# A change to a kernel

A Trainium2 kernel in raw Bass. Each change is traced through the code before it is run; then its result is given, and at the end why.

## The inputs

From the reference program:

~~~python
D_MODEL = 1024
BATCH = 1
SEQ = 256
DEPTH = 2
N_A_LAYERS = DEPTH // 2
N_B_LAYERS = DEPTH - N_A_LAYERS
N_DENSE = (DEPTH + 1) // 2
N_MOE = DEPTH // 2
HGRN_HEADS = 8
HGRN_HEAD_DIM = D_MODEL // HGRN_HEADS
HGRN_CHUNK = 64
NSA_HEADS = 16
NSA_KV_HEADS = 4
NSA_HPG = NSA_HEADS // NSA_KV_HEADS
NSA_HEAD_DIM = D_MODEL // NSA_HEADS
N_BRANCH = 3
CMP_BLOCK = 32
CMP_STRIDE = 16
CMP_HIDDEN = 256
SLC_BLOCK = 64
SLC_TOP = 16
WINDOW = 512
Q_BLOCK = 128
REL_BUCKETS = 32
REL_MAX_DIST = 2048
FFN_DIM = 2816
N_EXPERTS = 8
TOP_K = 2
EXPERT_DIM = 3584
NORM_EPS = 1e-6
NEG_INF = -1e30
FORCE_BONUS = 1e4
kernel_name = "hybrid_hgrn2_nsa_yoco_moe"
_drawn_inputs = setup_inputs
def setup_inputs(seed: int = 0) -> dict:
    key = jax.random.key(seed)
    ks = jax.random.split(key, 32)
    f32 = jnp.float32
    H, dh, G = NSA_HEADS, NSA_HEAD_DIM, NSA_KV_HEADS
    def nrm(k, shape, fan_in):
        return jax.random.normal(k, shape, f32) * fan_in ** -0.5
    def gain(k, shape):
        return 1.0 + 0.02 * jax.random.normal(k, shape, f32)
    return {
        'x': jax.random.normal(ks[0], (BATCH, SEQ, D_MODEL), f32),
        'norm_mix_g': gain(ks[1], (DEPTH, D_MODEL)),
        'norm_ffn_g': gain(ks[2], (DEPTH, D_MODEL)),
        'a_w_in': nrm(ks[3], (N_A_LAYERS, D_MODEL, 4 * D_MODEL), D_MODEL),
        'a_w_out': nrm(ks[4], (N_A_LAYERS, D_MODEL, D_MODEL), D_MODEL),
        'a_onorm_g': gain(ks[5], (N_A_LAYERS, HGRN_HEAD_DIM)),
        'lb_param': 0.1 * jax.random.normal(ks[6], (DEPTH, D_MODEL), f32),
        'kv_norm_g': gain(ks[7], (D_MODEL,)),
        'w_kv': nrm(ks[8], (D_MODEL, N_BRANCH * 2 * G * dh), D_MODEL),
        'k_norm_g': gain(ks[9], (N_BRANCH, dh)),
        'cmp_pos_k': 0.02 * jax.random.normal(ks[10], (CMP_BLOCK, dh), f32),
        'cmp_w1_k': nrm(ks[11], (CMP_BLOCK * dh, CMP_HIDDEN), CMP_BLOCK * dh),
        'cmp_w2_k': nrm(ks[12], (CMP_HIDDEN, dh), CMP_HIDDEN),
        'cmp_pos_v': 0.02 * jax.random.normal(ks[13], (CMP_BLOCK, dh), f32),
        'cmp_w1_v': nrm(ks[14], (CMP_BLOCK * dh, CMP_HIDDEN), CMP_BLOCK * dh),
        'cmp_w2_v': nrm(ks[15], (CMP_HIDDEN, dh), CMP_HIDDEN),
        'b_w_in': nrm(ks[16], (N_B_LAYERS, D_MODEL, H * dh + N_BRANCH * H), D_MODEL),
        'b_w_out': nrm(ks[17], (N_B_LAYERS, H * dh, D_MODEL), H * dh),
        'b_qnorm_g': gain(ks[18], (N_B_LAYERS, dh)),
        'rel_bias': 0.2 * jax.random.normal(ks[19], (REL_BUCKETS, H), f32),
        'ffn_w_gu': nrm(ks[20], (N_DENSE, D_MODEL, 2 * FFN_DIM), D_MODEL),
        'ffn_w_down': nrm(ks[21], (N_DENSE, FFN_DIM, D_MODEL), FFN_DIM),
        'moe_router': nrm(ks[22], (N_MOE, D_MODEL, N_EXPERTS), D_MODEL),
        'moe_w_gu': nrm(ks[23], (N_MOE, N_EXPERTS, D_MODEL, 2 * EXPERT_DIM), D_MODEL),
        'moe_w_down': nrm(ks[24], (N_MOE, N_EXPERTS, EXPERT_DIM, D_MODEL), EXPERT_DIM),
    }
def setup_inputs(seed=0):
    import zlib
    import numpy as np
    out = dict(_drawn_inputs(seed))
    spreads = {}
    factors = {'kv_norm_g': 5.87,
     'k_norm_g': 4.062,
     'cmp_pos_k': 22.76,
     'cmp_pos_v': 35.645,
     'b_qnorm_g': 3.703}
    for name, (base, spread) in spreads.items():
        noise = np.random.default_rng([zlib.crc32(name.encode()), seed]).standard_normal(out[name].shape)
        drawn = base * np.exp(spread * noise) if base else spread * noise
        out[name] = __import__('jax').numpy.asarray(drawn.astype(out[name].dtype))
    for name, factor in factors.items():
        out[name] = (out[name] * factor).astype(out[name].dtype)
    return out
~~~

## The kernel

This version passes the check below. Parts that the changes do not touch are left out, as marked.

~~~python
import math
from contextlib import ExitStack
import numpy as np
import concourse.bass as bass
from concourse import mybir
F32 = mybir.dt.float32
F32R = mybir.dt.float32r
I32 = mybir.dt.int32
U32 = mybir.dt.uint32
ALU = mybir.AluOpType
ACT = mybir.ActivationFunctionType
AX = mybir.AxisListType
P = 128
D = 1024
KC = D // P
T = 256
TT = T // P
BANKS = 8
RING, SLOT = 6, 2048
PAIRS = 3
HEADS_A = 8
CH = 32
NCH = T // CH
PER_TILE = NCH // TT
MID = CH // 2 - 1
FFN = 2816
FK = FFN // P
HB, G, HP, DH = 16, 4, 4, 64
ORDER = tuple(reversed(range(TT)))
CMP, STRIDE, HID = 32, 16, 256
NCMP = T // STRIDE - 1
ROWS_C = HB // 2 * NCMP
BUCKETS, MAXDIST = 32, 2048
# ... lines 34 to 40 stand in the diff
TURNS = -(-T // TILE)
ITEMS = 16
assert E + 2 * T // TILE < ITEMS and TURNS == 3
GROUPS = TILE // 32
WIDE = 1792
TILES = ED // WIDE
QUARTER = WIDE // 4
ROWS_DN = WIDE // P
# ... lines 49 to 55 stand in the diff
ITEM += tile_chunks("up", 1) + tile_chunks("dn", 0, range(KC // 2, KC)) + tile_chunks("dn", 1)
PER_ITEM = len(ITEM)
LAG = 4
KEPT = 6
PARTS, HI_AT, LO_AT = 4, 8, 16
assert PER_ITEM % DEEP == 0
# ... lines 62 to 69 left out
def constants():
# ... lines 71 to 83 left out
    c["own"] = p[:, None] // NCMP == np.arange(HB // 2)[None, :]
    c["seen"] = (p[:, None] + P * np.arange(TT)[None, :]) >= CMP - 1
    return {k: v.astype(np.float32) for k, v in c.items()}
def layout(c):
    at, out = 0, {}
    for k, v in c.items():
        out[k] = (at, v.shape[1])
        at += v.shape[1]
    return out, at
# ... lines 93 to 97 left out
    return win
ROW_MIX, ROW_FFN, ROW_KV, ROW_LB = 0, 2 * KC, 4 * KC, 5 * KC
ROW_O, ROW_Q, ROW_K, ROW_POS = 7 * KC, 7 * KC + 1, 7 * KC + 2, 7 * KC + 5
ROWS = ROW_POS + 2 * CMP * DH // P
def turned_with(u):
    return u - u % 2 if ORDER[u // HB] == 0 else u
def job_table():
    used, jobs, turn = [0] * BANKS, {}, [0]
    def job(name, bank=None, among=range(BANKS)):
        if bank is None:
            bank = among[turn[0] % len(among)]
            turn[0] += 1
        jobs[name] = (bank, used[bank])
        used[bank] += 1
# ... lines 112 to 124 left out
        for tt in range(TT):
# ... lines 126 to 131 left out
    for tt in range(TT):
# ... lines 133 to 149 left out
    for br in (1, 2):
# ... lines 151 to 157 left out
        job(("qsum", b))
    job(("hid",), 2)
    job(("hidT",), 3)
# ... lines 161 to 171 stand in the diff
        job(("OT", n), 5 + n % 2)
    turn[0] = 0
    for b in range(4):
# ... lines 175 to 193 left out
def stream_table():
# ... lines 195 to 204 left out
    raw, pair, slots, pairs = {}, {}, [0] * RING, [0] * PAIRS
    for n, name in enumerate(names):
        raw[name] = (n % RING, slots[n % RING])
        slots[n % RING] += 1
        if name[0] != "w1":
            m = sum(pairs) % PAIRS
# ... lines 211 to 213 left out
def trunk(nc, ins, out):
    J, JBASE, JTURN, JPER = job_table()
    HALVES, RAW, RAW_BASE, PAIR, PAIR_BASE = stream_table()
    CPOS, CWIDTH = layout(constants())
    ctx = ExitStack()
    with ctx:
        def sb(name, shape, dt=F32):
# ... lines 221 to 223 left out
        ring = sb("ring", [P, RING, SLOT])
        with nc.sbuf_tensor("more", [P, 2 * PAIRS, SLOT], F32) as more:
            pass
        w_hi = sb("w_hi", [P, PAIRS, SLOT], F32R)
        w_lo = sb("w_lo", [P, PAIRS, SLOT], F32R)
        with nc.sbuf_tensor("between", [P, 2, KC * T], F32) as between:
# ... lines 230 to 232 left out
        with nc.sbuf_tensor("silu_g", [P, KC, T], F32) as silu_g:
# ... lines 234 to 236 left out
        xn = sb("xn", [P, KC, T])
# ... lines 238 to 247 left out
        with nc.sbuf_tensor("o_hi", [P, KC * T], F32R) as o_hi:
            with nc.sbuf_tensor("o_gap", [P, KC * T], F32):
                with nc.sbuf_tensor("o_lo", [P, KC * T], F32R) as o_lo:
                    pass
        arena = sb("arena", [P, AR])
        ps = ctx.enter_context(nc.psum_tensor("ps", [P, BANKS, 512], F32))
# ... lines 254 to 256 left out
        def K(name):
            at, n = CPOS[name]
            return const[:, at:at + n]
        def area(at, *shape, parts=P):
            n = int(np.prod(shape))
            assert at + n <= AR, (at, n)
            v = arena[0:parts, at:at + n]
            if len(shape) == 1:
                return v
            letters = "abcd"[:len(shape)]
            return v.rearrange(f"p ({' '.join(letters)}) -> p {' '.join(letters)}",
                               **{x: s for x, s in zip(letters[1:], shape[1:])})
        x_in = area(0, TT, D)
        rows = area(2048, P)
        x_sq = area(2176, D)
        x_unit = area(3200, TT, D)
# ... lines 273 to 277 left out
        VA = area(12288, TT, D)
        GA = silu_g[:, :, :].rearrange("p (a k) t -> p a (k t)", a=TT)
# ... lines 280 to 288 left out
        def state(g, a):
            if STATE_AT[g, a] is None:
                return xn[:, 2 * g - 2:2 * g, :].rearrange("p a t -> p (a t)").rearrange("p (h e) -> p h e", e=P)
# ... lines 292 to 296 left out
        biasrow = area(6400, 2 * T, parts=HB)
        OT = xn
        QT = area(0, KC, T)
# ... lines 300 to 305 left out
        BD = area(9088, HB, T)
        VB = area(13664, 2, TT, G * DH)
        GH, GHV = area(14688, 2, G * NCMP), area(13184, 2, HB * NCMP)
        KCT = area(14928, G * NCMP)
        KCZ = area(14988, G, 2, NCMP)
        VCZ = between[0:ROWS_C, 0, KC * T - HB // 2 * P:KC * T].rearrange("p (j n) -> p j n", j=HB // 2)
        gates = area(15244, TT, 3 * HB)
        GB = xn[:, KC - 1, :]
        BOTH = 64 + G * NCMP
        qsq = silu_g
        ksq = [silu_g[:, 4 + 2 * br:6 + 2 * br, :] for br in range(2)]
        kcsq = area(8192, G * NCMP)
        LB = area(4096, KEPT, 2, T)
        PTB = between[:, 1, :].rearrange("p (u n) -> p u n", u=4)
        PC = area(8512, TT, HB, NCMP)
        PCS = area(7168, 3, TT * HB)
        RM = area(7296, TT * HB, 2)
        RS = area(7360, TT * HB, 2)
        RW = area(7424, TT * HB, 2)
        PCT = area(7488, TT, 2, P, parts=ROWS_C)
        acc = area(2048, TT, D)
        x_rows, item_x = area(0, TT, D), area(8000, GROUPS, PIECE)
        squares = area(4096, 4, 512)
        tok_ssq, tok_rstd, tok_part = area(11122, 2, TT), area(11126, TT), area(11128, TT)
        XT = area(8768, GROUPS, KC, 32)
        SU = area(4096, GROUPS, QUARTER)
        HT = [between[:, j, 0:GROUPS * QUARTER].rearrange("p (a b t) -> p a b t", a=GROUPS, t=32) for j in range(TILES)]
# ... lines 333 to 339 stand in the diff
        row_f = area(7488, TT, 2)
        row_at = area(7492, TT, 2).bitcast(U32)
        third_row, row_turn = area(7512, E), area(7520, TT, E)
        row_gap, row_later = area(7504, TT, 1), area(7506, TT, 1)
# ... lines 344 to 358 left out
        bank_free = [sem(f"bank_free{b}") for b in range(BANKS)]
        slot_ready = [sem(f"slot_ready{s}") for s in range(RING)]
# ... lines 361 to 366 left out
        hi_ready = [sem(f"hi_ready{m}") for m in range(PAIRS)]
        lo_ready = [sem(f"lo_ready{m}") for m in range(PAIRS)]
        half_used, w1_used = sem("half_used"), sem("w1_used")
        x_hi_ready, x_lo_ready, hid_hi, hid_lo = sem("x_hi_ready"), sem("x_lo_ready"), sem("hid_hi"), sem("hid_lo")
# ... lines 371 to 385 left out
        gelu_ready, sq_b, rs_b, norm_b, gates_ready = [sem(n) for n in ("gelu_ready", "sq_b", "rs_b", "norm_b", "gates_ready")]
        pc_shift, pc_exp, pc_ready = sem("pc_shift"), sem("pc_exp"), sem("pc_ready")
        row_max, exp_done, weight_ready, p_ready, pv_done = [sem(n) for n in ("row_max", "exp_done", "weight_ready", "p_ready", "pv_done")]
# ... lines 389 to 394 left out
        more_ready = [sem(f"more_ready{s}") for s in range(DEEP - RING)]
        chunk_used, hidden_turned, x_turned = sem("chunk_used"), sem("hidden_turned"), sem("x_turned")
        stored = sem("stored")
        def free_bank(eng, job):
            b, k = J[job]
            if k:
                eng.wait_ge(bank_free[b], k)
            return b
        def filled(eng, job):
            b, k = J[job]
            eng.wait_ge(bank_full[b], k + 1)
            return b
        def evacuated(eng, job):
            b, k = J[job]
            eng.wait_ge(bank_free[b], k + 1)
        def halves_used(eng, name):
            if name[0] == "dn" and name[1] < FFN // 256 - 1:
                eng.wait_ge(half_used, name[1] + 1)
            elif name[0] == "dn":
# ... lines 414 to 421 left out
        SPLIT = [n for n in HALVES if n in PAIR]
        PAIR_USER = {m: [n for n in SPLIT if PAIR[n][0] == m] for m in range(PAIRS)}
# ... lines 424 to 449 left out
        def refill(make, eng, name):
            n = SPLIT.index(name) + PAIRS
# ... lines 452 to 455 left out
        FIRST_FREE = sorted(range(PAIRS), key=lambda m: SPLIT.index(PAIR_USER[m][-1]))
        def users_done(eng, m):
            halves_used(eng, PAIR_USER[m][-1])
# ... lines 459 to 461 left out
            return w_hi[:, m, :], w_lo[:, m, :]
        def chunk_slot(m):
            s = m % DEEP
# ... lines 465 to 471 stand in the diff
            return v
        CHUNK_AT = {name: m for m, name in enumerate(ITEM)}
        FILLS = {m: (kind, j, GROUPS - 1) for m, (kind, j, q) in enumerate(ITEM) if kind != "dn" and q == KC - 1}
        FILLS[PER_ITEM - 1] = ("y", 1)
        ALONE = [m for m in range(PER_ITEM) if m not in FILLS]
        def item_chunk_used(eng, m, i):
# ... lines 478 to 480 left out
            else:
                eng.wait_ge(chunk_used, ALONE.index(m) + 1 + i * len(ALONE))
        def kept(eng, i):
            eng.wait_ge(rows_free, i + 1)
# ... lines 485 to 491 stand in the diff
                filled(eng, ("OT", u // 8))
            else:
                eng.wait_ge(pv_done, u - u // 8 + 1)
        block = ctx.enter_context(nc.Block())
        @block.sync
        def _(sp):
            for tt in range(TT):
                sp.dma_start(x_in[:, tt, :], ins["x"][0, P * tt:P * tt + P, :]).then_inc(x_loaded[tt], 16)
# ... lines 500 to 505 left out
            def slot_read(old):
                if old in PAIR:
                    sp.wait_ge(lo_ready[PAIR[old][0]], PAIR[old][1] + 1)
                elif old[1] % 2 == 0:
                    sp.wait_ge(w1_used, 1)
                else:
                    filled(sp, ("hid",))
            def small_loads():
                def row_load(at, src):
                    sp.dma_start(rows[at:at + src.shape[0], 0:src.shape[1]], src).then_inc(rows_loaded, 16)
                sp.dma_start(const[:, 2 * P:CWIDTH], ins["tables"][:, 2 * P:CWIDTH]).then_inc(const_loaded, 16)
# ... lines 517 to 520 left out
                for half in range(2):
                    for at, src in ((ROW_Q, ins["b_qnorm_g"]), (ROW_K, ins["k_norm_g"])):
                        n = src.shape[0]
                        sp.dma_start(rows[at:at + n, DH * half:DH * half + DH], src).then_inc(rows_loaded, 16)
                row_load(ROW_POS, ins["cmp_pos_k"].rearrange("(a b) d -> a (b d)", b=2))
                row_load(ROW_POS + CMP // 2, ins["cmp_pos_v"].rearrange("(a b) d -> a (b d)", b=2))
                sp.dma_start(w_router[:, :, :], ins["moe_router"][0].rearrange("(k p) e -> p k e", p=P)).then_inc(small_loaded, 16)
                sp.dma_start(w_gate[:, :, :], ins["b_w_in"][0].rearrange("(k p) n -> p k n", p=P)[:, :, D:D + 3 * HB]).then_inc(small_loaded, 16)
                for s, n in enumerate(("cmp_w2_k", "cmp_w2_v")):
                    for twice in range(2):
                        sp.dma_start(w2[:, s, :, twice, :], ins[n].rearrange("(k p) d -> p k d", p=P)).then_inc(small_loaded, 16)
                sp.dma_start(tb[0:BUCKETS, :], ins["rel_bias"]).then_inc(small_loaded, 16)
                sp.dma_start(x_gain[:, :], ins["norm_ffn_g"][1].rearrange("(p k) -> p k", k=KC)).then_inc(small_loaded, 16)
            for n, name in enumerate(HALVES):
                s, _k = RAW[name]
                if n == PAIRS:
                    small_loads()
                if n >= RING:
                    old = HALVES[n - RING]
# ... lines 540 to 543 left out
                if kind in which:
                    sp.dma_start(by_cols, columns(w_in, which[kind] * D + 256 * c, 256)).then_inc(slot_ready[s], 16)
                elif kind == "mixA":
                    sp.dma_start(by_cols, columns(w_out_a, 256 * c, 256)).then_inc(slot_ready[s], 16)
                elif kind in ("ga", "up"):
                    at = (FFN if kind == "up" else 0) + 256 * c
                    sp.dma_start(by_cols, columns(gu, at, 256)).then_inc(slot_ready[s], 16)
                elif kind == "dn":
                    sp.dma_start(by_rows, down[256 * c:256 * c + 256, :].rearrange("(k p) n -> p k n", p=P)).then_inc(slot_ready[s], 16)
                elif kind in ("kv0", "k", "v"):
                    at = 512 * c + (256 if kind == "v" else 0) if kind != "kv0" else 256 * c
                    sp.dma_start(by_cols, columns(kv, at, 256)).then_inc(slot_ready[s], 16)
                elif kind == "qB":
                    sp.dma_start(by_cols, columns(w_b, 256 * c, 256)).then_inc(slot_ready[s], 16)
                elif kind == "w1":
                    w1 = ins["cmp_w1_k" if c < 2 else "cmp_w1_v"].rearrange("(a k p) n -> a p k n", a=2, p=P)
                    sp.dma_start(by_cols, w1[c % 2]).then_inc(slot_ready[s], 16)
                else:
                    sp.dma_start(by_cols, columns(w_out_b, 256 * c, 256)).then_inc(slot_ready[s], 16)
            evacuated(sp, ("down", 3))
            for n in range(E + 2 * T // TILE):
                sp.dma_start(item_rows.ap()[n], hT[0:TILE, 0:KC // 2, :].rearrange("p c t -> p (c t)")).then_inc(rows_set, 16)
            e_gu, e_down = ins["moe_w_gu"][0], ins["moe_w_down"][0]
            def load_item(i, e, slot_free):
                w_gu = e_gu[bass.ds(e, 1)].rearrange("o (p k) n -> p (o k) n", p=P)
                w_dn = e_down[bass.ds(e, 1)].rearrange("o (j p r) d -> p (o j) (r d)", j=TILES, p=P)
                for m, (kind, j, q) in enumerate(ITEM):
                    v, ready, _before = chunk_slot(m)
                    slot_free(m, i)
                    if kind == "dn":
                        sp.dma_start(v, w_dn[:, j, WIDE * q:WIDE * q + WIDE]).then_inc(ready, 16)
                    else:
                        at = (ED if kind == "up" else 0) + WIDE * j
                        sp.dma_start(v, w_gu[:, q, at:at + WIDE]).then_inc(ready, 16)
            def after_dense(m, i):
# ... lines 579 to 586 stand in the diff
                n, i = (m - DEEP, i) if m >= DEEP else (m - DEEP + PER_ITEM, i - 1)
                item_chunk_used(sp, n, i)
            load_item(0, 0, after_dense)
            with sp.Fori(1, E) as i:
                load_item(i, i, after_item)
            sp.wait_ge(routed, 1)
            n_items = sp.value_load(route[0:1, ITEMS:ITEMS + 1], min_val=E, max_val=ITEMS - 1)
            with sp.If(n_items > E):
                with sp.Fori(E, n_items) as i:
                    e = sp.value_load(route[0:1, bass.ds(i, 1)], min_val=0, max_val=E - 1)
                    load_item(i, e, after_item)
            for tt in range(TT):
                sp.wait_ge(combined, tt + 1)
                sp.dma_start(out[0, P * tt:P * tt + P, :], acc[:, tt, :]).then_inc(stored, 16)
            sp.wait_ge(stored, 16 * TT)
        @block.gpsimd
        def _(pool):
# ... lines 604 to 619 left out
            def add_squares(s):
                pool.wait_ge(squared, 4 * s)
                pool.tensor_tensor(xn[:, 0:4, :], xn[:, 0:4, :], xn[:, 4:8, :], ALU.add).then_inc(pool_added, 1)
                pool.wait_ge(pool_added, s)
                pool.tensor_tensor(xn[:, 0:2, :], xn[:, 0:2, :], xn[:, 2:4, :], ALU.add).then_inc(squares_added, 1)
# ... lines 625 to 633 left out
            pool.tensor_tensor(w_gate[:, :, :], w_gate[:, :, :], mix_gain.unsqueeze(2).to_broadcast([P, KC, 3 * HB]), ALU.mult).then_inc(gate_folded, 1)
# ... lines 635 to 637 left out
            pool.dma_start(scratch.ap().rearrange("p h x -> h p x"),
                           biasrow[:, 0:row].unsqueeze(1).to_broadcast([HB, COPIES, row])).then_inc(rows_out, 16)
            add_squares(2)
            pool.wait_ge(rows_out, 16)
            for p in range(0, P, COPIES):
                pool.dma_start(BD[p:p + COPIES, :, :], bass.AP(scratch, P - 1 - p, [[HB * row - 1, COPIES], [row, HB], [1, T]])).then_inc(bias_in, 16)
# ... lines 644 to 656 left out
            def by_parity(keys, half, br, r):
                return keys[half, br, :, :].rearrange("p (j r) t -> p r j t", r=2)[:, r, :, :]
            for br in range(2):
                pool.wait_ge(keys_scaled, br + 1)
# ... lines 661 to 667 stand in the diff
            steps = [0]
            def link(ins_):
                steps[0] += 1
                ins_.then_inc(pool_step, 1)
                pool.wait_ge(pool_step, steps[0])
# ... lines 673 to 767 left out
        def _(act):
            steps = [0]
            def link(ins_):
                steps[0] += 1
                ins_.then_inc(act_step, 1)
                act.wait_ge(act_step, steps[0])
# ... lines 774 to 784 left out
            def square_all():
                for b in range(4):
                    act.activation(xn[:, 2 * b:2 * b + 2, :], hT[:, 2 * b:2 * b + 2, :], ACT.Square).then_inc(squared, 1)
            def token_factors(s):
# ... lines 789 to 791 left out
                act.activation(rstd[:, :], ps[:, b, 0:T], ACT.Ln, bias=eps[:, :], scale=1.0 / D).then_inc(bank_free[b], 1)
# ... lines 793 to 936 left out
            for b in range(4):
# ... lines 938 to 940 left out
                act.activation(qsq[:, 2 * b:2 * b + 2, :], QT[:, 2 * b:2 * b + 2, :], ACT.Square).then_inc(query_squared, 1)
# ... lines 942 to 970 left out
            for s in range(len(units) + LAG):
                if s < len(units):
                    w = P * (units[s][0] + 1)
                    for br in range(2):
# ... lines 975 to 979 left out
                        act.activation(v, v, ACT.Exp, bias=RM[:, s, br:br + 1], scale=-1.0, accum_out=RS[:, s, br:br + 1]).then_inc(exp_done, 1)
# ... lines 981 to 987 left out
                if s in CMP_AT:
                    tt = CMP_AT.index(s)
                    act.wait_ge(pc_shift, ORDER.index(tt) + 1)
# ... lines 991 to 1024 left out
            for tt in range(TT):
                act.activation(tok_rstd[:, tt:tt + 1], tok_ssq[:, 1, tt:tt + 1], ACT.Ln, bias=tok_part[:, tt:tt + 1], scale=1.0 / D).then_inc(act_step, 1)
# ... lines 1027 to 1060 left out
        def _(dve):
            steps = [0]
            def link(ins_):
                steps[0] += 1
                ins_.then_inc(dve_step, 1)
                dve.wait_ge(dve_step, steps[0])
# ... lines 1067 to 1079 left out
            for c in range(KC):
# ... lines 1081 to 1084 left out
                if c % 2 == 1:
                    last.then_inc(x_lo_ready, 1)
            def x_lo_of(v):
                x_pieces[0] += 1
                dve.wait_ge(x_hi_ready, x_pieces[0])
                dve.tensor_tensor(x_lo[:, v[0]], v[1], x_hi[:, v[0]].bitcast(F32), ALU.subtract).then_inc(x_lo_ready, 1)
# ... lines 1091 to 1094 left out
            def scaled_lo(gain):
                for b in range(4):
# ... lines 1097 to 1101 left out
                    last.then_inc(x_lo_ready, 1)
# ... lines 1103 to 1139 left out
            def states(tt, a):
                dve.wait_ge(dec_ready, a + 1)
                for c in range(PER_TILE):
# ... lines 1143 to 1147 left out
                    for n in range(4):
                        at = (4 * a + n) * NCH + g
# ... lines 1150 to 1152 left out
            def gated_heads(b):
                a = b // 2
                evacuated(dve, ("g", b))
                for tt in range(TT):
                    k = filled(dve, ("O", tt, a))
                    for h in (2 * b, 2 * b + 1):
                        at = HEADS_A * tt + h
# ... lines 1160 to 1165 left out
            def heads_lo(b):
                x_pieces[0] += 1
                dve.wait_ge(x_hi_ready, x_pieces[0])
                dve.scalar_tensor_tensor(o_lo[:, 512 * b:512 * b + 512], ps[:, 6 + b % 2, :], cols[:, ROW_O:ROW_O + 1],
                                         o_hi[:, 512 * b:512 * b + 512].bitcast(F32), ALU.mult, ALU.subtract).then_inc(x_lo_ready, 1)
# ... lines 1171 to 1201 left out
            def residual(name):
                for b in range(4):
# ... lines 1204 to 1208 left out
                    if name == "mixB" and b == 2:
                        dve.wait_ge(tok_squared, 2)
                        dve.tensor_scalar(tok_part, tok_ssq[:, 0, :], 1.0 / D, EPS, ALU.mult, ALU.add).then_inc(tok_part_ready, 1)
# ... lines 1212 to 1237 left out
            dve.tensor_copy(biasrow, ps[0:HB, k, :]).then_inc(bank_free[k], 1)
# ... lines 1239 to 1247 left out
            for br in (1, 2):
# ... lines 1249 to 1257 left out
                for par in range(2):
                    half = slice(DH * par, DH * par + DH)
                    last = dve.scalar_tensor_tensor(KT[half, br - 1, :, :].rearrange("p (j r) t -> p r j t", r=2)[:, par],
                                                    key_scaled[half, br - 1, :, :], cols[half, ROW_K + br:ROW_K + br + 1],
                                                    ksq[br - 1][half], ALU.mult, ALU.mult)
                last.then_inc(keys_scaled, 1)
            def query_scaled(b):
                k = filled(dve, ("qB", b))
                dve.tensor_tensor(QT[:, 2 * b:2 * b + 2, :], by_token(k), per_token, ALU.mult).then_inc(bank_free[k], 1)
            query_scaled(0)
            refill(make_lo, dve, ("qB", 0))
            for s in range(2):
                dve.wait_ge(shifted, 16 * 8)
                for g in range(G):
                    src = X2[:, s, g, :]
                    src = bass.AP(src.tensor, src.offset, [src.ap[0], [2, CMP // 2], [STRIDE, NCMP]])
                    at = ROW_POS + s * CMP // 2
                    dve.tensor_tensor(RC[:, s, :, NCMP * g:NCMP * g + NCMP], src,
                                      cols[:, at:at + CMP // 2].unsqueeze(2).to_broadcast([P, CMP // 2, NCMP]),
# ... lines 1277 to 1280 left out
            link(dve.tensor_scalar(gates, gates, 1.0, None, ALU.add))
            link(dve.reciprocal(gates, gates))
            link(dve.tensor_scalar(cols[:, ROW_Q:ROW_Q + 1], cols[:, ROW_Q:ROW_Q + 1], DH ** -0.5, None, ALU.mult))
            for b in range(4):
# ... lines 1285 to 1287 left out
                dve.scalar_tensor_tensor(QT[:, v, :], QT[:, v, :], cols[:, ROW_Q:ROW_Q + 1], qsq[:, v, :], ALU.mult, ALU.mult).then_inc(norm_b, 1)
            def biased(s):
                tt, h = units[s]
                w = P * (tt + 1)
                k = filled(dve, ("L", s))
                if s >= KEPT:
                    filled(dve, ("PT", turned_with(s - KEPT)))
                for br in range(2):
                    last = dve.tensor_tensor_reduce(LB[:, s % KEPT, br, 0:w], ps[:, k, w * br:w * br + w], BD[:, h, T - w:T], -1.0, HUGE,
                                                    ALU.add, ALU.min, RM[:, s, br:br + 1])
                    if br == 0:
                        last.then_inc(row_max, 1)
                    else:
                        last.then_inc(bank_free[k], 1)
            dve.wait_ge(bias_in, 16 * P // COPIES)
            for n in range(3):
# ... lines 1304 to 1306 left out
            def cmp_scores(tt):
                pc = PC[:, tt, :, :]
                mx = PCS[:, 0, HB * tt:HB * tt + HB]
# ... lines 1310 to 1313 left out
                k = filled(dve, ("LC", tt))
                dve.tensor_tensor(pc[:, :, 0:reach], ps[:, k, 0:HB * NCMP].rearrange("p (h m) -> p h m", m=NCMP)[:, :, 0:reach],
                                  bass.AP(BD.tensor, BD.offset + ends, [BD.ap[0], [T, HB], [STRIDE, reach]]),
                                  ALU.add).then_inc(bank_free[k], 1)
                evacuated(dve, ("LC", tt))
                link(dve.reduce_max(mx, pc, AX.X))
                dve.tensor_sub(pc, pc, mx.unsqueeze(2).to_broadcast([P, HB, NCMP])).then_inc(pc_shift, 1)
            def cmp_weights(tt):
                pc = PC[:, tt, :, :]
                sm, wt = PCS[:, 1, HB * tt:HB * tt + HB], PCS[:, 2, HB * tt:HB * tt + HB]
                dve.wait_ge(pc_exp, ORDER.index(tt) + 1)
                link(dve.reduce_sum(sm, pc, AX.X))
                link(dve.reciprocal(wt, sm))
# ... lines 1327 to 1333 stand in the diff
                    dve.tensor_copy(PCT[:, tt, :, :], ps[0:ROWS_C, k, 0:T].rearrange("p (a t) -> p a t", a=2)).then_inc(bank_free[k], 1)
                if s == 1:
                    dve.wait_ge(rs_b, 7)
                    evacuated(dve, ("kc",))
                    dve.wait_ge(keys_zero, 1)
                    for par in range(2):
                        half = slice(DH * par, DH * par + DH)
                        last = dve.scalar_tensor_tensor(KCZ[half, :, par, :], KCT[half].rearrange("p (g n) -> p g n", g=G), cols[half, ROW_K:ROW_K + 1],
                                                        kcsq[half].rearrange("p (g n) -> p g n", g=G), ALU.mult, ALU.mult)
                    last.then_inc(norm_b, 1)
                if s == 4:
                    k = filled(dve, ("vc",))
                    wide = [ROWS_C, HB // 2, DH]
# ... lines 1347 to 1352 left out
                    lo_part(dve, ("mixB", 2), s - LO_AT)
                if 2 < s < len(units):
                    biased(s)
                if s in CMP_AT:
# ... lines 1357 to 1372 stand in the diff
            residual("mixB")
            k = filled(dve, ("logits",))
            dve.tensor_copy(lg, ps[:, k, 0:TT * E].rearrange("p (a e) -> p a e", a=TT)).then_inc(bank_free[k], 1)
            evacuated(dve, ("logits",))
# ... lines 1377 to 1386 left out
            dve.tensor_copy(acc[:, 0, 512:D], ps[:, HTOK[1], :]).then_inc(bank_free[HTOK[1]], 1)
# ... lines 1388 to 1407 left out
            dve.reciprocal(tw[:, :, 1:2], tw[:, :, 1:2]).then_inc(top_sig, 1)
# ... lines 1409 to 1446 left out
        def _(pe):
            ident, ones, halves = K("ident"), K("ones"), K("halves")
            def mm(o, w, x, start, stop, **kw):
                return pe.matmul(o, w, x, start=start, stop=stop, **kw)
# ... lines 1451 to 1493 left out
            def project(name, wait_x):
# ... lines 1495 to 1497 left out
                def sweep(weights, part, first, final):
                    for m in range(2):
                        for c in range(KC):
                            if wait_x and m == 0 and c % 2 == 0 and weights is w_hi:
                                pe.wait_ge(x_lo_ready if part else x_hi_ready, x_pieces[0] + c // 2 + 1)
# ... lines 1503 to 1555 left out
            def chunk_scores():
# ... lines 1557 to 1560 left out
                for tt in range(TT):
                    for h in range(HEADS_A):
                        at = CH * (HEADS_A * tt + h)
# ... lines 1564 to 1586 left out
            def heads_turned(b):
                if b >= 2:
                    pe.wait_ge(x_lo_ready, 4 + b - 1)
# ... lines 1590 to 1628 left out
            def down(j):
                pair = pair_ready(pe, ("dn", j))
                pe.wait_ge(hid_lo, j + 1)
                for k in range(2):
                    first, final = j == 0 and k == 0, j == FFN // 256 - 1 and k == 1
                    h = [hid[:, j % 2, part, T * k:T * k + T] for part in range(2)]
                    for m in range(KC):
                        b = J[("down", m // 2)][0]
                        w = [v[:, D * k + P * m:D * k + P * m + P] for v in pair]
# ... lines 1638 to 1642 left out
            for j in range(FFN // 256 + 1):
# ... lines 1644 to 1648 left out
                if j == 1:
                    for n in range(4):
                        free_bank(pe, ("down", n))
# ... lines 1652 to 1654 left out
            b = free_bank(pe, ("biasw",))
            mm(ps[0:HB, b, :], tb[:, :], OH[:, 0:2 * T], True, True).then_inc(bank_full[b], 1)
# ... lines 1657 to 1659 left out
            for br in (1, 2):
# ... lines 1661 to 1663 left out
                b = free_bank(pe, ("ksum", br))
                mm(ps[:, b, :], halves, ksq[br - 1], True, True).then_inc(bank_full[b], 1)
            pe.wait_ge(gate_folded, 1)
            b = free_bank(pe, ("gate",))
# ... lines 1668 to 1672 left out
            for n in range(4):
                pe.wait_ge(query_squared, n + 1)
                b = free_bank(pe, ("qsum", n))
                mm(ps[:, b, :], halves, qsq[:, 2 * n:2 * n + 2, :], True, True).then_inc(bank_full[b], 1)
            def cmp_scores(tt, piece):
                pe.wait_ge(norm_b, 5)
                b = J[("LC", tt)][0] if piece else free_bank(pe, ("LC", tt))
                for j in range(HB // 4 * piece, HB // 4 * piece + HB // 4):
                    last = mm(ps[:, b, 2 * NCMP * j:2 * NCMP * j + 2 * NCMP], QT[:, j, P * tt:P * tt + P],
                              KCZ[:, 2 * j // HP, :, :], True, True)
                if piece:
                    last.then_inc(bank_full[b], 1)
            def scores(u):
                tt, h = units[u]
                w = P * (tt + 1)
                pe.wait_ge(norm_b, h // 4 + 1)
                for n in range(2):
                    free_bank(pe, ("L", u + n))
                for n in range(2):
                    half, b = slice(DH * n, DH * n + DH), J[("L", u + n)][0]
                    mm(ps[:, b, 0:2 * w].rearrange("p (b t) -> p b t", b=2), QT[half, h // 2, P * tt:P * tt + P],
                       KT[half, 0:2, h // HP, 0:w], True, True).then_inc(bank_full[b], 1)
            def cmp_turned(tt):
                pe.wait_ge(pc_ready, ORDER.index(tt) + 1)
                b = free_bank(pe, ("PCT", tt))
                for a in range(2):
                    last = pe.transpose(ps[0:ROWS_C, b, P * a:P * a + P], PC[:, tt, 8 * a:8 * a + 8, :].rearrange("p h n -> p (h n)"), ident)
                last.then_inc(bank_full[b], 1)
            def turned(u):
                tt = units[u][0]
                pe.wait_ge(p_ready, u + 1)
                pe.wait_ge(p2_ready, u + 1)
                b = free_bank(pe, ("PT", u)) if turned_with(u) == u else J[("PT", turned_with(u))][0]
                for br in range(2):
                    for s in range(tt + 1):
                        at = P * ((tt + 1) * br + s) + T * (u - turned_with(u))
                        last = pe.transpose(ps[:, b, at:at + P], LB[:, u % KEPT, br, P * s:P * s + P], ident)
                if tt or u % 2 == 1:
                    last.then_inc(bank_full[b], 1)
            def values(u):
                tt, h = units[u]
                g = h // HP
                b = J[("OT", u // 8)][0]
                if u % 8 == 0:
                    free_bank(pe, ("OT", u // 8))
                evacuated(pe, ("PCT", tt))
                evacuated(pe, ("vc",))
                out_at = P * (h // 2 % 4)
                mm(ps[:, b, out_at:out_at + P], VCZ[:, h // 2, :], PCT[:, tt, h // 8, :], True, False, skip_group_check=True)
                for n in range(2):
                    evacuated(pe, ("PT", turned_with(u + n)))
                for br in range(2):
                    for s in range(tt + 1):
                        at = P * ((tt + 1) * br + s)
                        final = br == 1 and s == tt
                        for n in range(2):
                            last = mm(ps[DH * n:DH * n + DH, b, out_at:out_at + P], VB[:, br, s, DH * g:DH * g + DH],
                                      PTB[:, (u + n) % 4, at:at + P], False, final, skip_group_check=True)
# ... lines 1731 to 1733 left out
            b = free_bank(pe, ("hid",))
            for half in range(2):
                w = [raw_arrived(pe, ("w1", 2 * s + half)).rearrange("p (k n) -> p k n", n=HID) for s in range(2)]
                for k in range(CMP // 4):
                    for s in range(2):
                        last = mm(ps[64 * s:64 * s + G * NCMP, b, 0:HID], RC[:, s, CMP // 4 * half + k, :], w[s][:, k, :],
                                  half == 0 and k == 0, half == 1 and k == CMP // 4 - 1, skip_group_check=True)
                last.then_inc(w1_used if half == 0 else bank_full[b], 1)
# ... lines 1742 to 1744 left out
            b = free_bank(pe, ("hidT",))
# ... lines 1746 to 1749 left out
            b = free_bank(pe, ("kc",))
            for m in range(2):
                last = mm(ps[:, b, 0:G * NCMP], w2[:, 0, m, :, :].rearrange("p a d -> p (a d)"), GH[:, m, :], m == 0, m == 1)
            last.then_inc(bank_full[b], 1)
            evacuated(pe, ("hidT",))
            b = free_bank(pe, ("vc",))
            for a in range(2):
                for m in range(2):
                    last = mm(ps[0:ROWS_C, b, DH * a:DH * a + DH], GHV[:, m, ROWS_C * a:ROWS_C * a + ROWS_C], w2[:, 1, m, 0, :], m == 0, m == 1)
# ... lines 1759 to 1761 left out
            mm(ps[:, b, 0:G * NCMP], halves, kcsq, True, True).then_inc(bank_full[b], 1)
# ... lines 1763 to 1800 left out
            logits(range(KC // 2, KC)).then_inc(bank_full[J[("logits",)][0]], 1)
# ... lines 1802 to 1806 left out
            mm(ps[:, b, 2 * E:3 * E], ones, mask[:, 1, :], False, True, skip_group_check=True).then_inc(bank_full[b], 1)
# ... lines 1808 to 1820 left out
            def item_products(i):
# ... lines 1822 to 1836 left out
                def down_row(j, r):
                    first, final = j == 0 and r == 0, j == TILES - 1 and r == ROWS_DN - 1
                    for a in range(GROUPS):
# ... lines 1840 to 1842 left out
                        at = PIECE * (a % 2)
# ... lines 1844 to 1887 left out
~~~

## The check

Each version is built for the chip and then run in the instruction-level simulator with its race detector on. The run must end, and the outputs must be finite and agree with the reference within bounds. A version can fail by a data race, a semaphore race, a deadlock, NaN or inf, wrong values, a read of memory that it has not written, or a refusal by the build. The simulator fills memory that was never written with NaN and refuses most reads of bytes that still belong to an earlier tile. The race detector takes semaphore waits and drains, with what follows from them, as order. Queue order serves between TensorE's matmuls and transposes, except in the row-tile case below; on another engine it does not order a compute instruction's write after an earlier compute instruction's read, whatever the distance. It also counts as data races, when nothing orders them, two engines on one PSUM bank and 32-partition quadrant, reads included; two matmuls from different row tiles of one tiling mode into one bank and quadrant; and two Pool instructions in which different Q7 cores both read or both write the same 16 partitions, the cores being counted from each operand's start partition. A wait on an engine's compute instruction covers its earlier compute instructions. Most reads of SBUF or PSUM bytes last written under another tensor's name are refused, padding included.

## Change 1, to the kernel above

~~~diff
--- before.py
+++ after.py
@@ -34,7 +34,6 @@
 COPIES = 16
 NEG = -1e30
 HUGE = 3.0e38
-BY_VECTOR = (0,)
 E, ED = 8, 3584
 EK = ED // P
 TILE = 96
@@ -49,7 +48,7 @@
 PIECE = D // 4
 PIECES = WIDE // PIECE
 assert WIDE * TILES == ED and PIECE * PIECES == WIDE and ROWS_DN * D == KC * WIDE
-DEEP = 12
+DEEP, ONCE = 16, 4
 def tile_chunks(kind, j, qs=range(KC)):
     return [(kind, j, q) for q in qs]
 ITEM = tile_chunks("gate", 0) + tile_chunks("up", 0) + tile_chunks("gate", 1) + tile_chunks("dn", 0, range(KC // 2))
@@ -161,11 +160,14 @@
     job(("kc",), 7)
     job(("vc",), 6)
     job(("kcsum",), 5)
-    for tt in ORDER:
-        job(("LC", tt), 7)
-        job(("PCT", tt), 7)
     for u in range(TT * HB):
-        job(("L", u), (0, 1, 4)[u % 3])
+        if u in (0, HB):
+            job(("LC", ORDER[u // HB]), 7 - u // HB)
+            job(("PCT", ORDER[u // HB]), 7 - u // HB)
+        if u < HB // 2:
+            job(("L", u), (0, 1, 4)[u % 3])
+        else:
+            job(("L", u), (4, 0, 1, 7)[u % 4])
         if turned_with(u) == u:
             job(("PT", u), 2 + (u // 2 if ORDER[u // HB] == 0 else u) % 2)
     for n in range(TT * 2):
@@ -333,7 +335,9 @@
         yt = area(6144, GROUPS, PIECE)
         x_mark = area(7536, 1)
         sel = area(7168, TT, TILE)
-        picked_rows = [[area(11400 + 2048 * a + D * tt, D) for a in range(2)] for tt in range(TT)]
+        picked_rows = [[area(11400 * a + D * tt, D) for a in range(2)] for tt in range(TT)]
+        late_slots = [v[:, :, :].rearrange("p k t -> p (k t)")[:, 0:WIDE] for v in (silu_g, xn)]
+        late_slots += [area(11400 + WIDE * n, WIDE) for n in range(2)]
         at_row, row_hit = area(7424, TT, E), area(7440, TT, 2, E)
         first_row, second_row = area(7472, E), area(7480, E)
         spare = area(7500, 1)
@@ -465,7 +469,10 @@
             if s < RING:
                 return ring[:, s, 0:WIDE], slot_ready[s], RAW_BASE[s]
             s -= RING
-            return more[:, FIRST_FREE[s // 2] + PAIRS * (s % 2), 0:WIDE], more_ready[s], 0
+            if s < ONCE:
+                return late_slots[s], more_ready[s], 0
+            at = s - ONCE
+            return more[:, FIRST_FREE[at // 2] + PAIRS * (at % 2), 0:WIDE], more_ready[s], 0
         def chunk_arrived(eng, m, i):
             v, ready, before = chunk_slot(m)
             eng.wait_ge(ready, 16 * (before + m // DEEP + 1) + i * (16 * PER_ITEM // DEEP))
@@ -485,7 +492,7 @@
         def bank_count(name, i):
             b, k = JTURN[name]
             return b, JBASE[b] + k + i * JPER[b]
-        CMP_AT = [4 + HB // 2 * ORDER.index(tt) for tt in range(TT)]
+        CMP_AT = [4 + HB // 4 * ORDER.index(tt) for tt in range(TT)]
         units = [(tt, h) for tt in ORDER for h in range(HB)]
         def pv_release(eng, u):
             if u % 8 == 7:
@@ -579,8 +586,12 @@
                 if m < RING:
                     old = [n for n in HALVES if RAW[n][0] == m][-1]
                     slot_read(old)
+                elif m == RING:
+                    sp.wait_ge(norm_b, 4)
+                elif m < RING + ONCE:
+                    sp.wait_ge(x_lo_ready, 24)
                 elif m < DEEP:
-                    users_done(sp, FIRST_FREE[(m - RING) // 2])
+                    users_done(sp, FIRST_FREE[(m - RING - ONCE) // 2])
                 else:
                     item_chunk_used(sp, m - DEEP, 0)
             def after_item(m, i):
@@ -661,7 +672,7 @@
                 pool.dma_start(by_parity(KT, low, br, 1), by_parity(KT, high, br, 1)).then_inc(keys_copied, 16)
                 pool.dma_start(by_parity(KT, high, br, 0), by_parity(KT, low, br, 0)).then_inc(keys_copied, 16)
             for u, (tt, h) in enumerate(units):
-                pool.wait_ge(weight_ready, u + 1)
+                pool.wait_ge(weight_ready, u // 2 + 1)
                 v = LB[:, u % KEPT, 1, 0:P * (tt + 1)]
                 pool.tensor_scalar(v, v, RW[:, u, 1:2], None, ALU.mult).then_inc(p2_ready, 1)
             pool.wait_ge(counted, 1)
@@ -1327,7 +1338,7 @@
                 link(dve.scalar_tensor_tensor(wt, gates[:, tt, :].rearrange("p (h b) -> p h b", b=3)[:, :, 0],
                                               K("seen")[:, tt:tt + 1], wt, ALU.mult, ALU.mult))
                 dve.tensor_tensor(pc, pc, wt.unsqueeze(2).to_broadcast([P, HB, NCMP]), ALU.mult).then_inc(pc_ready, 1)
-            for s in range(len(units) + 1):
+            for s in range(len(units) + 2):
                 if s - 3 in CMP_AT:
                     tt = CMP_AT.index(s - 3)
                     k = filled(dve, ("PCT", tt))
@@ -1357,16 +1368,17 @@
                     cmp_scores(CMP_AT.index(s))
                 if s - 1 in CMP_AT:
                     cmp_weights(CMP_AT.index(s - 1))
-                if s >= 1:
-                    u = s - 1
+                if s >= 3 and s % 2 == 1:
+                    u = s - 3
                     tt, h = units[u]
-                    dve.wait_ge(exp_done, 2 * u + 2)
-                    link(dve.reciprocal(RW[:, u, :], RS[:, u, :]))
-                    dve.tensor_tensor(RW[:, u, :], RW[:, u, :], gates[:, tt, 3 * h + 1:3 * h + 3], ALU.mult).then_inc(weight_ready, 1)
-                    dve.wait_ge(weight_ready, u + 1)
-                    for br in BY_VECTOR:
-                        v = LB[:, u % KEPT, br, 0:P * (tt + 1)]
-                        dve.tensor_scalar(v, v, RW[:, u, br:br + 1], None, ALU.mult).then_inc(p_ready, 1)
+                    dve.wait_ge(exp_done, 2 * u + 4)
+                    link(dve.reciprocal(RW[:, u:u + 2, :], RS[:, u:u + 2, :]))
+                    by_head = gates[:, tt, 3 * h:3 * h + 6].rearrange("p (n b) -> p n b", b=3)
+                    dve.tensor_tensor(RW[:, u:u + 2, :], RW[:, u:u + 2, :], by_head[:, :, 1:3], ALU.mult).then_inc(weight_ready, 1)
+                    dve.wait_ge(weight_ready, u // 2 + 1)
+                    for n in range(2):
+                        v = LB[:, (u + n) % KEPT, 0, 0:P * (tt + 1)]
+                        dve.tensor_scalar(v, v, RW[:, u + n, 0:1], None, ALU.mult).then_inc(p_ready, 1)
             pv_release(dve, len(units) - 3)
             input_lo(OT)
             dve.wait_ge(rows_set, 16 * (E + 2 * T // TILE))
~~~

### Trace

1. The hunks in order.
- `BY_VECTOR` removed.
- `DEEP` 12 → 16, new `ONCE = 4`; `more_ready` grows to 10 semaphores.
- `job_table`: "LC"/"PCT" on bank 7 for tt=1 and bank 6 for tt=0; "L" for u ≥ 8 on `(4, 0, 1, 7)[u % 4]`.
- `picked_rows` moves to arena 0 and 11400; new `late_slots` over `silu_g`, `xn`, arena 11400 and 13192.
- `chunk_slot`: slots 6..9 are `late_slots`, slots 10..15 are `more`.
- `CMP_AT` from [12, 4] to [8, 4].
- `after_dense`: waits `norm_b` 4 (m=6) and `x_lo_ready` 24 (m=7..9).
- Pool waits `weight_ready` at `u // 2 + 1`.
- The DVE loop runs s to 33 and scales two units at each odd s.

2. `PER_ITEM`: 8+8+8+4+8+4+8 = 48, and 48 % 16 = 0, so the assert holds. `chunk_arrived` uses 16·48//16 = 48 per item, three loads per slot. For s=10..15, `at // 2` is 0..2, inside `FIRST_FREE`, and agrees with `(m - RING - ONCE) // 2`.

3. Shapes. `silu_g` and `xn` flatten to 2048 columns, of which 1792 are taken. The arena slots end at 13192 and 14984. The printed `gates` ends at 15244+96 = 15340, so the `area` assert is met. `by_head` is [P,2,3] sliced to [P,2,2], matching `RW[:, u:u+2, :]`. u is even, so both heads share tt; h=14 gives columns 42:48 of 48. All operands are SBUF float32 on VectorE.

4. Slot 6: does `norm_b >= 4` cover every reader of the first 1792 columns of `silu_g`? `qsq = silu_g`, and `ksq` is rows 4..7 of it. DVE reads `qsq[:, v, :]` in the four `scalar_tensor_tensor(...).then_inc(norm_b, 1)`. The `ksq` reads on DVE come earlier in the same queue, and a wait on an engine's compute instruction covers its earlier compute instructions.
TensorE reads `ksq` in "ksum" and `qsq` in "qsum". The DVE ops consume factors derived from those banks, but the waits in lines 1285 to 1287 are left out. The later readers are the expert matmuls, which read through the same `silu_g` handle the DMA wrote, after `chunk_arrived`. No stale-name read is shown.

5. Slots 7..9: is 24 the count after `input_lo(OT)`? Increments: first input 4 (`c % 2 == 1` over 8), `heads_lo` 4 (`heads_turned` waits `4 + b - 1`), then the FFN input. The remaining groups are in omitted lines. Groups of four give 12 after the FFN input, 16 and 20 for the two gains of kv and qB, and 24 for `OT`, which is `xn`. That fits, although the printed lines do not fix it.
With 24 at that point, DVE has read `OT`, and `OT` follows all `values`, the readers of `VB` (13664..14687). `BD` (9088..13183), `GHV`, `GH` and `KCT` are read earlier by DVE or by TensorE ahead of `values`. `tok_part` ends at 11130, below 11400. `KCZ` at 14988 and `gates` lie above 14984.
`squares = area(4096, ...)` holds the later squares. The printed `add_squares` calls on `xn` precede attention.

6. `picked_rows`: a=0 gives 0..2047, over `x_rows`; a=1 gives 11400..13447, over both arena slots. The gathers are in omitted Pool lines, so their waits cannot be quoted. The a=1 gathers fetch expert results up to the last item's, which exist only after its down matmuls. Slots 8 and 9 last carry m=40, 41, chunks of `("dn", 1)`, read before the "y" fill at m=47. `acc` at 2048 is not touched.

7. `weight_ready`: one increment per odd s from 3 to 33, 16 in total. u=0 at s=3 waits `exp_done >= 4`, units 0 and 1. u=30 at s=33 waits 64 = 2·32, the final count. Pool at u=30, 31 waits 16. DVE waits `u // 2 + 1` before reading `RW`. `p_ready` still rises once per unit in order, to 32, as `turned` expects. Counts close.

8. Does the later scaling deadlock against `LB` with `KEPT = 6`? `biased(s)` waits PT of unit s−6.
- tt=1: unit s−6 was scaled at step s−3 or s−4.
- tt=0: s=22 needs the pair 16, 17, scaled at s=19.
- `exp_done` for u+1 = s−2 needs `biased(s−2)`, already issued.
With `LAG = 4`, ScalarE at step s presumably copies PT of unit s−4 after exp(s). For even s that unit is scaled at DVE step s−1, for odd s at step s−2. DVE step s−1 needs only exp(s−3), which comes after the copy of unit s−8. No cycle appears. The offset is read from the loop bound alone, since lines 991 to 1024 are left out.

9. Bank 7 order: "hid" 2, "hidT" 3, "kc" 7 (count k), then at u=0 LC(1) k+1, PCT(1) k+2, then L11, L15, up to L31. DVE issue order: "kc" evacuated at s=1, LC(1) at s=4, PCT(1) copy at s=7, `biased(11)` at s=11. This matches the table.
Bank 4: L2, L5, L8, L12. Bank 0: L0, L3, L6, L9. Bank 1: L1, L4, L7, L10, L14. Each pair in `scores` lands on two banks: (8,9) on 4,0; (10,11) on 1,7. The two row tiles `half` therefore never share a bank, which the Trainium skill, PSUM — Partial Sum Buffer, forbids. A row tile returning to a bank passes `free_bank` first.

10. Bank 6 order: "vc", LC(0), PCT(0) at u=16 in the table, then OT1 and OT3 (`5 + n % 2`). "PT" uses banks 2 and 3 only, and no "L" uses 6. DVE: "vc" at s=4, `cmp_scores(0)` at s=8 (`CMP_AT.index(8)` = 0), `cmp_weights` at s=9, PCT(0) copy at s=11.
OT1 starts at `values(8)` with `free_bank`, needing the PCT(0) copy. Can TensorE stall there before `cmp_turned(0)`? The schedule in lines 1763 to 1800 is left out. `CMP_AT` is shared by the engines. `values(8)` needs units 8, 9 scaled at DVE step 11, after that copy in the same step. `cmp_turned(0)` needs only `pc_ready` 2 from step 9. The old placement had the same offsets from `CMP_AT`, now four steps earlier, ahead of `values(8)`.

11. Semaphore order of `pc_shift`, `pc_exp`, `pc_ready`: tt=1 at s=4, 5 gives count 1; tt=0 at s=8, 9 gives count 2, equal to `ORDER.index(tt) + 1`. `PC`, `PCS` and `PCT` are indexed by tt, so the closer spacing overlaps nothing. `s - 3 in CMP_AT` hits 7 and 11 only. The added s=33 triggers only the last pair.

12. New DVE neighbours: `reciprocal` is linked, the `tensor_tensor` is waited through `weight_ready`, and the two `tensor_scalar` ops write different `LB` slots. The next write to a slot, `biased(u+6)`, waits its PT fill, which follows `p_ready` and `p2_ready`. Pool writes branch 1 after `weight_ready`, which follows ScalarE's exp.

13. Weighing. No printed line shows a certain fault. The bank tables, counts and indices agree. The riskiest new access is the DMA into `xn` and arena 11400..14983, closed by `sp.wait_ge(x_lo_ready, 24)` if 24 is the `OT` count, as the tally in step 5 indicates. Next come the `picked_rows` gathers and the bank 6 schedule. A data race is the likeliest failure, a deadlock second; a pass is forecast.

Verdict before the run: it passes the check (chance of passing: 66 in 100).

### Result

The version passed the check. It also gave the right result on a Trainium2 chip.

## Why change 1 passed

A near version failed with a data race:

~~~text
PsumBankConflict: PSUM bank conflict (core 0): PE WRITE(ps) and the earlier DVE READ(ps) both use PSUM bank 0, partitions 0-31, and nothing orders them: the earlier instruction is DVE instruction #411 and engine PE is only synchronized with DVE instructions through #407.
[cut]
~~~

From that version to this one:

~~~diff
--- before.py
+++ after.py
@@ -101,6 +101,4 @@
 def turned_with(u):
     return u - u % 2 if ORDER[u // HB] == 0 else u
-def logits_at(u):
-    return u // 2 % 2 * T if u >= HB else 0
 def job_table():
     used, jobs, turn = [0] * BANKS, {}, [0]
@@ -169,8 +167,6 @@
         if u < HB // 2:
             job(("L", u), (0, 1, 4)[u % 3])
-        elif u < HB:
+        else:
             job(("L", u), (4, 0, 1, 7)[u % 4])
-        else:
-            job(("L", u), u % 2)
         if turned_with(u) == u:
             job(("PT", u), 2 + (u // 2 if ORDER[u // HB] == 0 else u) % 2)
@@ -1309,5 +1305,5 @@
                     filled(dve, ("PT", turned_with(s - KEPT)))
                 for br in range(2):
-                    last = dve.tensor_tensor_reduce(LB[:, s % KEPT, br, 0:w], ps[:, k, logits_at(s) + w * br:logits_at(s) + w * br + w], BD[:, h, T - w:T], -1.0, HUGE,
+                    last = dve.tensor_tensor_reduce(LB[:, s % KEPT, br, 0:w], ps[:, k, w * br:w * br + w], BD[:, h, T - w:T], -1.0, HUGE,
                                                     ALU.add, ALU.min, RM[:, s, br:br + 1])
                     if br == 0:
@@ -1704,10 +1700,8 @@
                 pe.wait_ge(norm_b, h // 4 + 1)
                 for n in range(2):
-                    b, k = J[("L", u + n)]
-                    pe.wait_ge(bank_free[b], k - 1 if u > HB else k)
+                    free_bank(pe, ("L", u + n))
                 for n in range(2):
                     half, b = slice(DH * n, DH * n + DH), J[("L", u + n)][0]
-                    at = logits_at(u + n)
-                    mm(ps[:, b, at:at + 2 * w].rearrange("p (b t) -> p b t", b=2), QT[half, h // 2, P * tt:P * tt + P],
+                    mm(ps[:, b, 0:2 * w].rearrange("p (b t) -> p b t", b=2), QT[half, h // 2, P * tt:P * tt + P],
                        KT[half, 0:2, h // HP, 0:w], True, True).then_inc(bank_full[b], 1)
             def cmp_turned(tt):
~~~

The weak place is the reuse of the "L" banks. `scores` writes `ps[:, b, 0:2 * w]` on TensorE, and `biased` reads that bank on VectorE. The deciding rule comes from the message and from the Trainium skill, PSUM — Partial Sum Buffer, which agree: two engines may not use one bank and quadrant unordered. The skill page adds that disjoint columns do not help; the message says nothing of columns.

`free_bank(pe, ("L", u + n))` keeps this right. It waits for the bank's full count k, which `biased` raises on its second read, `last.then_inc(bank_free[k], 1)`, and that covers the first read too. With `(4, 0, 1, 7)[u % 4]` a bank returns after four units, and a pair lands on two banks.

The near version put units 16 and above on bank `u % 2`, alternated columns with `logits_at`, and waited `k - 1 if u > HB else k`. On bank 0, L18 is written at columns 256..511 once L13 is freed, with nothing ordering it after the reads of L16 at columns 0..255. That is likely the pair behind #411; the message names bank 0, partitions 0-31 and the two engines, but neither the units nor the columns. The near version on a chip: not run. The skill page reports `PSUM_COLLISION` for such overlap.

The trace in hindsight. The forecast was right. Step 9 decided it: its bank lists recount correctly and it closes on `free_bank`, although it argued from row tiles instead of TensorE against VectorE. Its "never share a bank" holds only within a pair: bank 0 takes L0 and then L3, which come from different row tiles, and `free_bank` is what orders them. Step 13 ranked the slot DMA as riskiest and left this place out.

Step 8 is false in "needs only exp(s−3)": that step first runs `biased(s−1)`, which waits on the fill of L(s−1) and on the PT fill for unit s−7.

Resting on left-out lines or a guess: step 4 (the waits behind `norm_b`), step 5 (the tally of 24), step 6 (the gathers), step 8 (the `LAG` offset), step 10 (TensorE's schedule). The pass settles these for the check, and the chip run gave the right result.

To carry over. When a change reassigns PSUM banks among matmul jobs, list each bank's jobs in order and check that each job's matmuls are ordered after the other engines' reads of the previous job in the same quadrants, as by waiting for its evacuation count in full. Moving to other columns of the same bank does not replace that wait.
